# A change to a kernel

A Trainium2 kernel in raw Bass. Each change is traced through the code before it is run; then its result is given, and at the end why.

## The inputs

From the reference program:

~~~python
D_MODEL = 1024
BATCH = 1
SEQ = 256
DEPTH = 1
N_META = 16
N_HEADS = 8
HEAD_DIM = 64
ATTN_WIDTH = N_HEADS * HEAD_DIM
IDX_HEADS = 8
IDX_DIM = 64
TOPK_MAX = 256
Q_BLOCK = 64
CONV_CH = 512
CONV_WIDTH = 31
N_BUCKETS = 32
MAX_DISTANCE = 128
N_EXPERTS = 32
TOP_K_EXPERTS = 4
D_FF = 1024
SWIGLU_LIMIT = 7.0
SWIGLU_ALPHA = 1.702
EPS = 1e-6
IDX_SCALE = (IDX_DIM ** -0.5) * (IDX_HEADS ** -0.5)
COL_Q = ATTN_WIDTH
COL_K = ATTN_WIDTH
COL_V = ATTN_WIDTH
COL_IQ = IDX_HEADS * IDX_DIM
COL_IK = IDX_DIM
COL_IW = IDX_HEADS
COL_GLU = 2 * CONV_CH
COL_GATE = 2 * D_MODEL
SPLIT_POINTS = (COL_Q,
                COL_Q + COL_K,
                COL_Q + COL_K + COL_V,
                COL_Q + COL_K + COL_V + COL_IQ,
                COL_Q + COL_K + COL_V + COL_IQ + COL_IK,
                COL_Q + COL_K + COL_V + COL_IQ + COL_IK + COL_IW,
                COL_Q + COL_K + COL_V + COL_IQ + COL_IK + COL_IW + COL_GLU)
_drawn_inputs = setup_inputs
def setup_inputs(seed: int = 0) -> dict:
    key = jax.random.key(seed)
    ks = jax.random.split(key, 24)
    f32 = jnp.float32
    nrm = lambda k, shape, s: jax.random.normal(k, shape, f32) * s
    return {
        "x": nrm(ks[0], (BATCH, SEQ, D_MODEL), 1.0),
        "meta_tokens": nrm(ks[1], (N_META, D_MODEL), 1.0),
        "rel_bias": nrm(ks[2], (N_BUCKETS, N_HEADS), 0.5),
        "norm_mix": 1.0 + nrm(ks[3], (DEPTH, D_MODEL), 0.02),
        "w_in": nrm(ks[4], (DEPTH, D_MODEL, IN_COLS), D_MODEL ** -0.5),
        "b_gate": nrm(ks[5], (DEPTH, 2 * D_MODEL), 0.1),
        "w_attn_out": nrm(ks[6], (DEPTH, ATTN_WIDTH, D_MODEL), ATTN_WIDTH ** -0.5),
        "conv_w": nrm(ks[7], (DEPTH, CONV_WIDTH, CONV_CH), CONV_WIDTH ** -0.5),
        "conv_b": nrm(ks[8], (DEPTH, CONV_CH), 0.01),
        "conv_ln_g": 1.0 + nrm(ks[9], (DEPTH, CONV_CH), 0.02),
        "conv_ln_b": nrm(ks[10], (DEPTH, CONV_CH), 0.01),
        "w_conv_out": nrm(ks[11], (DEPTH, CONV_CH, D_MODEL), CONV_CH ** -0.5),
        "w_out": nrm(ks[12], (DEPTH, D_MODEL, D_MODEL), D_MODEL ** -0.5),
        "norm_ffn": 1.0 + nrm(ks[13], (DEPTH, D_MODEL), 0.02),
        "w_router": nrm(ks[14], (DEPTH, D_MODEL, N_EXPERTS), D_MODEL ** -0.5),
        "b_router": nrm(ks[15], (DEPTH, N_EXPERTS), 0.01),
        "w_up_gate": nrm(ks[16], (DEPTH, N_EXPERTS, D_MODEL, 2 * D_FF), D_MODEL ** -0.5),
        "b_up_gate": nrm(ks[17], (DEPTH, N_EXPERTS, 2 * D_FF), 0.01),
        "w_down": nrm(ks[18], (DEPTH, N_EXPERTS, D_FF, D_MODEL), D_FF ** -0.5),
        "b_down": nrm(ks[19], (DEPTH, N_EXPERTS, D_MODEL), 0.01),
        "norm_final": 1.0 + nrm(ks[20], (D_MODEL,), 0.02),
    }
def setup_inputs(seed=0):
    import zlib
    import numpy as np
    out = dict(_drawn_inputs(seed))
    spreads = {}
    factors = {'conv_b': 4.287,
     'conv_ln_g': 3.755,
     'conv_ln_b': 8.0,
     'b_router': 3.087,
     'b_up_gate': 8.0,
     'b_down': 8.0,
     'norm_final': 2.952}
    for name, (base, spread) in spreads.items():
        noise = np.random.default_rng([zlib.crc32(name.encode()), seed]).standard_normal(out[name].shape)
        drawn = base * np.exp(spread * noise) if base else spread * noise
        out[name] = __import__('jax').numpy.asarray(drawn.astype(out[name].dtype))
    for name, factor in factors.items():
        out[name] = (out[name] * factor).astype(out[name].dtype)
    return out
~~~

## The kernel

This version passes the check below. Parts that the changes do not touch are left out, as marked.

~~~python
from contextlib import ExitStack
import numpy as np
import concourse.bass as bass
from concourse import mybir
F32 = mybir.dt.float32
I32 = mybir.dt.int32
U32 = mybir.dt.uint32
ALU = mybir.AluOpType
ACT = mybir.ActivationFunctionType
AX_X = mybir.AxisListType.X
P = 128
META = 16
D = 1024
KD = D // P
SEQ = 256
QT = SEQ // P
T = META + SEQ
HEADS = 8
# ... lines 19 to 22 left out
CH = 512
CT = CH // P
TAPS = 31
NB = 32
E = 32
FF = 1024
CAP = 64
PASS_CAP = 2 * CAP
PASSES = SEQ // PASS_CAP
PAIRS = E // 2
# ... lines 33 to 37 left out
UNIT_COLS = 256
# ... lines 39 to 42 left out
FRONT = [("in", C_GLU + CH), ("in", C_GLU), ("in", C_GLU + CH + UNIT_COLS), ("in", C_GLU + UNIT_COLS),
# ... lines 44 to 48 left out
NF = len(FRONT)
# ... lines 50 to 55 left out
V_MIX, V_FFN, V_CB, V_LG, V_LB, V_BG = 0, 8, 16, 20, 24, 28
V_ROWS = 44
# ... lines 58 to 61 left out
def layer(nc, x, meta, rel_bias, norm_mix, w_in, b_gate, w_attn_out, conv_w, conv_b, ln_g, ln_b,
          w_conv_out, w_out, norm_ffn, w_router, b_router, w_ug, b_ug, w_down, b_down, norm_final,
          bucket_rows, out):
    with ExitStack() as ctx:
        def sb(name, shape, dt=F32):
            return ctx.enter_context(nc.sbuf_tensor(name, shape, dt))
        def sem(name):
            return ctx.enter_context(nc.semaphore(name))
        ring = sb("ring", [P, RING, SLOT])
        x_nat = sb("x_nat", [P, QT, D])
        gate_region = sb("gate_region", [P, 16 * SEQ])
        x_scaled = gate_region[:, 0:3 * D].rearrange("p (i n) -> p i n", i=3)
        meta_nat = gate_region[:, 3 * D:4 * D]
        gates = gate_region[:, :].rearrange("p (i n) -> p i n", i=16)
        h_scaled = gate_region[:, 0:2 * D].rearrange("p (i n) -> p i n", i=2)
# ... lines 77 to 92 left out
        bd_sb = qk_region[0:E, 2 * FF:2 * FF + D]
# ... lines 94 to 100 left out
        squares = pt_region[:, CT * SEQ:2 * CT * SEQ].rearrange("p (c t) -> p c t", c=CT)
# ... lines 102 to 109 left out
        conv = conv_region[:, :].rearrange("p (c t) -> p c t", c=CT)
# ... lines 111 to 122 left out
        give_more = [v_region[:, D:D + 2 * SEQ].rearrange("p (i n) -> p i n", i=QT), score[:, :, 0:SEQ]]
        give_more_t = pt_region[:, D:2 * D].rearrange("p (e c t) -> p e c t", e=2, c=2)
        ln_rows = glu_region[:, 0:2 * SEQ].rearrange("p (i t) -> p i t", i=2)
        ident = sb("ident", [P, P])
        ones = sb("ones", [P, P])
        mean_w = sb("mean_w", [P, P])
        before = sb("before", [P, P])
        number = sb("number", [P, P])
        eps_col = sb("eps_col", [P, 1])
        vec_rows = pt_region[0:V_ROWS, 1600:1600 + P]
        vec = sb("vec", [P, V_ROWS])
        cw_rows = pt_region[0:TAPS, 1088:1088 + CH]
        cw = sb("cw", [P, CT, TAPS])
# ... lines 136 to 140 left out
        stat = sb("stat", [P, 16])
        top8 = sb("top8", [P, QT, 8])
# ... lines 143 to 148 left out
        rlog = sb("rlog", [P, QT, E])
        ridx = sb("ridx", [P, QT, 8], U32)
        ridxf = sb("ridxf", [P, QT, 8])
        rexp = sb("rexp", [P, QT, 4])
        hot = sb("hot", [P, QT, 4, E])
        chosen = sb("chosen", [P, QT, E])
        combine_w = sb("combine_w", [P, QT, E])
        combine_t = sb("combine_t", [E, SEQ])
        place = sb("place", [P, QT, E * PASSES + 2])
        weight = sb("weight", [P, QT, E * PASSES + 2])
        counts = sb("counts", [P, 8])
        two_blocks = sb("two_blocks", [P, E * PASSES], I32)
        bodies = sb("bodies", [P, 1], I32)
        dram_toe = nc.dram_tensor("toeplitz_rows", (P, HEADS, NTOE), F32, kind="Internal").ap()
# ... lines 163 to 169 stand in the diff
        toe_stored = sem("toe_stored")
        toe_loaded = sem("toe_loaded")
        router_loaded = sem("router_loaded")
        ebias_loaded = sem("ebias_loaded")
        gfin_loaded = sem("gfin_loaded")
        slot_loaded = [sem(f"slot{i}_loaded") for i in range(RING)]
        unit_used = sem("unit_used")
# ... lines 177 to 179 left out
        dve_chain = sem("dve_chain")
        ss_ready = sem("ss_ready")
        root_ready = sem("root_ready")
        scaled_ready = sem("scaled_ready")
        vec_ps_ready = sem("vec_ps_ready")
        vec_ready = sem("vec_ready")
# ... lines 186 to 192 left out
        tile_dve = sem("tile_dve")
# ... lines 194 to 196 left out
        relu_ready = sem("relu_ready")
        relu_used = sem("relu_used")
        seen_ready = sem("seen_ready")
        bias_ready = sem("bias_ready")
        qk_ready = sem("qk_ready")
        logit_ready = sem("logit_ready")
# ... lines 203 to 206 left out
        attn_copied = sem("attn_copied")
        glu_ready = sem("glu_ready")
        conv_ready = sem("conv_ready")
        mean_ready = sem("mean_ready")
        centred_ready = sem("centred_ready")
        squares_ready = sem("squares_ready")
        var_ready = sem("var_ready")
        ln_root = sem("ln_root")
# ... lines 215 to 217 left out
        merged_ready = sem("merged_ready")
        h2_ps_ready = sem("h2_ps_ready")
        h2_ready = sem("h2_ready")
        hs_ready = sem("hs_ready")
        hst_ready = sem("hst_ready")
        hf_act = sem("hf_act")
        hf_dve = sem("hf_dve")
        rlog_ready = sem("rlog_ready")
# ... lines 226 to 231 stand in the diff
        pick_ready = sem("pick_ready")
        pick2_ready = sem("pick2_ready")
# ... lines 234 to 263 left out
        tiles += [("gate", i, 13 + i // 2, P * (i % 2)) for i in range(16)]
        first = {}
        for n, (kind, *_) in enumerate(tiles):
            first.setdefault(kind, n)
        NT = len(tiles)
        U_AO, U_CO, U_WO = 21, 23, 25
        def read_by(n):
            if n >= NT:
                return tile_dve, 4 + n - NT + 1
            dve = sum(k == "a" for k, *_ in tiles[:n + 1])
            return (tile_dve, dve) if tiles[n][0] == "a" else (tile_act, n + 1 - dve)
# ... lines 275 to 280 stand in the diff
                        sp.wait_ge(unit_used, u - RING + 1)
                    dst = ring[:, slot_of(u), :]
# ... lines 283 to 321 left out
        def _(pool):
# ... lines 323 to 349 left out
            for i in range(QT):
# ... lines 351 to 354 left out
                nc.gpsimd.tensor_tensor(probs[i], probs[i], left_out, ALU.add).then_inc(bias_ready, 1)
        CONSTS = 13
        @block.scalar
        def _(act):
            chain = [0]
            def link(ins):
                chain[0] += 1
# ... lines 362 to 370 stand in the diff
                act.dma_start(cw_rows, conv_w).then_inc(cw_loaded, 16)
                act.wait_ge(zeroed, 6)
                act.dma_start(rel_sb[0:NB, :], rel_bias).then_inc(rel_loaded, 16)
# ... lines 374 to 381 stand in the diff
                                     accum_out=stat[0:n, i:i + 1]).then_inc(ss_ready, 1)
            act.wait_ge(ss_ready, 3)
            act.wait_ge(zeroed, 6)
            nc.scalar.activation(stat[:, 3:5], stat[:, 0:2], ACT.Sqrt, scale=1.0 / D,
                                 bias=eps_col[:]).then_inc(root_ready, 1)
            nc.scalar.activation(stat[0:META, 5:6], stat[0:META, 2:3], ACT.Sqrt, scale=1.0 / D,
                                 bias=eps_col[0:META]).then_inc(root_ready, 1)
            act.wait_ge(vec_ready, 2)
            for k in range(4):
                act.wait_ge(xt_ready, k + 1)
                nc.scalar.activation(hn[:, k, :], ps[k][:, 0:T], ACT.Copy,
                                     scale=vec[:, V_MIX + k:V_MIX + k + 1]).then_inc(hn_act, 1)
# ... lines 394 to 405 left out
            def read_tile(n):
                kind, i, _, _ = tiles[n]
                bank = ps[n % 4]
                act.wait_ge(tile_ready, n + 1)
                if kind == "g":
                    if i >= 2:
                        act.wait_ge(tile_dve, i - 1)
                    ins = nc.scalar.activation(glu_sig[:, i % 2, :], bank[:, 0:T], ACT.Sigmoid)
                elif kind == "iq":
                    ins = nc.scalar.copy(iq[:, i, :], bank[:, 0:SEQ])
                elif kind == "ik" and i == 0:
                    act.wait_ge(pool_done, CONSTS)
                    nc.scalar.copy(ik_half[0:64, 0, :], bank[0:64, 0:T]).then_inc(idx_ready, 1)
                    ins = nc.scalar.copy(iw_t[64:72, :], bank[64:72, META:T])
                elif kind == "ik":
                    ins = nc.scalar.copy(ik_half[64:128, 1, :], bank[64:128, 0:T])
                elif kind == "q":
                    ins = nc.scalar.copy(q_t[:, i, :], bank[:, 0:SEQ])
                elif kind == "k":
                    nc.scalar.copy(k_half[0:64, 2 * i, :], bank[0:64, 0:T]).then_inc(idx_ready, 1)
                    ins = nc.scalar.copy(k_half[64:128, 2 * i + 1, :], bank[64:128, 0:T])
                elif kind == "v":
                    ins = nc.scalar.copy(v_sb[0:KEYN[i], i, :], bank[0:KEYN[i], :])
                else:
                    if i == 0:
                        act.wait_ge(hn_dve, 4)
                    ins = nc.scalar.activation(gates[:, i, :], bank[:, 0:SEQ], ACT.Sigmoid,
                                               bias=vec[:, V_BG + i:V_BG + i + 1])
                ins.then_inc(tile_act, 1)
# ... lines 435 to 448 left out
            def softmax_exp(i):
                act.wait_ge(max_ready, i + 1)
                for h in range(HEADS):
                    nc.scalar.activation(probs[i][:, h, :], probs[i][:, h, :], ACT.Exp,
                                         bias=sneg[:, i, h:h + 1],
                                         accum_out=ssum[:, i, h:h + 1]).then_inc(exp_ready, 1)
            def copy_probs(i):
# ... lines 456 to 459 left out
                for r, (s, g) in enumerate(groups):
                    act.wait_ge(attn_ps_ready, r0 + r + 1)
                    nc.scalar.copy(probs_t[0:KEYN[s], s, 4 * g:4 * g + 4, :],
                                   ps[4 + (r0 + r) % 4][0:KEYN[s], :].rearrange("p (h q) -> p h q", h=4)
                                   ).then_inc(attn_copied, 1)
                r = r0 + len(groups)
# ... lines 466 to 492 stand in the diff
            act.dma_start(bu_sb, b_ug).then_inc(ebias_loaded, 16)
            act.dma_start(bd_sb, b_down).then_inc(ebias_loaded, 16)
            for i in range(QT):
                act.wait_ge(h2_ready, 2 * i + 2)
                if i == 0:
# ... lines 498 to 506 stand in the diff
                                     scale=vec[:, V_FFN + k:V_FFN + k + 1]).then_inc(hf_act, 1)
            act.wait_ge(rmax_ready, 1)
# ... lines 509 to 515 stand in the diff
            act.wait_ge(plan_ready, 1)
            n_bodies = act.value_load(bodies[0:1, 0:1], min_val=PAIRS // 2,
                                      max_val=PASSES * PAIRS // 2)
            for signal in (sig_ready[1], actt_ready[1], givet_ready[1], y_act, y_more_act):
                act.sem_inc(signal, 1)
# ... lines 521 to 564 left out
            nc.scalar.activation(stat[:, 8:10], stat[:, 6:8], ACT.Sqrt, scale=1.0 / D,
                                 bias=eps_col[:]).then_inc(fin_root, 1)
        @block.vector
        def _(dve):
            chain = [0]
            def link(ins, behind=0):
                chain[0] += 1
# ... lines 572 to 582 stand in the diff
                n = P if i < QT else META
# ... lines 584 to 589 stand in the diff
                                        ALU.mult).then_inc(hn_dve, 1)
            dve.wait_ge(pool_done, CONSTS)
            for n, (kind, i, _, _) in enumerate(tiles):
                if kind == "a":
                    dve.wait_ge(tile_ready, n + 1)
                    dve.wait_ge(tile_act, i + 1)
                    nc.vector.tensor_tensor(glu[:, i, TAPS - 1:], ps[n % 4][:, 0:T], glu_sig[:, i % 2, :],
                                            ALU.mult).then_inc(tile_dve, 1)
# ... lines 598 to 609 left out
            for r in range(TOPK // 8):
                for i in range(QT):
                    link(nc.vector.max(top8[:, i, :], score[:, i, 0:SEEN[i]]), behind=1)
                for i in range(QT):
                    link(nc.vector.match_replace(score[:, i, 0:SEEN[i]], top8[:, i, :],
                                                 score[:, i, 0:SEEN[i]], TAKEN), behind=1)
            link(nc.vector.tensor_scalar(ssum[:, 0, :], iw[:, 0, :], 0.0, None, ALU.mult))
# ... lines 617 to 627 stand in the diff
                                                          vec[:, V_CB + c:V_CB + c + 1], ALU.mult, ALU.add)
                        else:
# ... lines 630 to 636 stand in the diff
                for h in range(HEADS):
                    m = QT * HEADS + i * HEADS + h
                    dve.wait_ge(qk_ready, m + 1)
                    nc.vector.scalar_tensor_tensor(
                        out=probs[i][:, h, :], in0=ps[4 + m % 4][:, 0:w], scalar=DH ** -0.5,
                        in1=probs[i][:, h, :], op0=ALU.mult, op1=ALU.add).then_inc(logit_ready, 1)
                dve.wait_ge(logit_ready, HEADS * (i + 1))
                link(nc.vector.tensor_reduce(smax[:, i, :], probs[i], AX_X, ALU.max))
                nc.vector.tensor_scalar(sneg[:, i, :], smax[:, i, :], -1.0, None, ALU.mult).then_inc(max_ready, 1)
            def softmax_scale(i):
                dve.wait_ge(exp_ready, HEADS * (i + 1))
                link(nc.vector.reciprocal(srec[:, i, :], ssum[:, i, :]))
# ... lines 649 to 675 stand in the diff
                    dve.wait_ge(tile_ready, n + 1)
                    if half == 0:
                        dve.wait_ge(tile_act, NT - 4)
                        nc.vector.tensor_tensor(merged[:, k, :], ps[n % 4][:, 0:SEQ], gates[:, k, :],
                                                ALU.mult).then_inc(tile_dve, 1)
                    else:
                        nc.vector.tensor_tensor(gates[:, KD + k, :], ps[n % 4][:, 0:SEQ],
                                                gates[:, KD + k, :], ALU.mult).then_inc(tile_dve, 1)
                        dve.wait_ge(tile_dve, 4 + KD + k + 1)
# ... lines 685 to 698 stand in the diff
                dve.wait_ge(hst_ready, k // 2 + 1)
                dve.wait_ge(hf_act, k // 2 + 1)
                nc.vector.tensor_scalar(hf[:, k, :], ps[k // 2][:, SEQ:2 * SEQ],
                                        vec[:, V_FFN + k:V_FFN + k + 1], None, ALU.mult).then_inc(hf_dve, 1)
# ... lines 703 to 752 stand in the diff
                        nc.vector.tensor_scalar(
                            dst[:, i, e * CAP:(e + 1) * CAP], number[:, q * CAP:(q + 1) * CAP],
                            place[:, i, bass.ds(pair_expert + e, 1)],
                            weight[:, i, bass.ds(pair_expert + e, 1)] if weighted else None,
                            ALU.is_equal, *([ALU.mult] if weighted else [])).then_inc(signal, 1)
# ... lines 758 to 763 left out
            def copy_picked(dst, q, value):
                dve.wait_ge(gather_ready[q], value)
                for j, src in enumerate((t0_ps, t1_ps)):
                    g_ffn = vec[:, V_FFN + 4 * j:V_FFN + 4 * j + 4].unsqueeze(2).broadcast_to([P, 4, P])
                    nc.vector.tensor_tensor(dst[:, 4 * j:4 * j + 4, :],
# ... lines 769 to 784 stand in the diff
            def expert(g, b, e, blocks):
# ... lines 786 to 843 left out
            for i in range(QT):
                for c in range(2):
                    part = h2[:, i, c * 512:(c + 1) * 512]
                    nc.vector.tensor_tensor(part, acc[2 * i + c][:, :], part, ALU.add).then_inc(sum_ready, 1)
# ... lines 848 to 853 stand in the diff
        @block.tensor
        def _(pe):
            mm = nc.tensor.matmul
# ... lines 857 to 859 left out
            for c in range(CT):
# ... lines 861 to 871 stand in the diff
            pe.wait_ge(rel_loaded, 32)
# ... lines 873 to 878 left out
            def front_unit(u, n, kk=KD):
                pe.wait_ge(slot_loaded[slot_of(u)], 16 * (loads_before(u) + 1))
                return ring[:, slot_of(u), 0:kk * n].rearrange("p (k n) -> p k n", k=kk)
            used = [0]
            def project(n):
                kind, i, u, c = tiles[n]
                if n >= 4:
                    pe.wait_ge(*read_by(n - 4))
                bank = ps[n % 4]
                if kind == "v":
                    ws = [front_unit(u + j, UNIT_COLS) for j in range(2)]
                    for j, w in enumerate(ws):
                        for k in range(KD):
                            ins = mm(bank[0:KEYN[i], j * UNIT_COLS:(j + 1) * UNIT_COLS],
                                     hn[:, k, KEY0[i]:KEY0[i] + KEYN[i]], w[:, k, :],
                                     start=(k == 0), stop=(k == KD - 1))
                elif kind == "ik":
                    w = front_unit(u, C_GLU - C_IK)
                    rows = slice(0, 72) if i == 0 else slice(64, 128)
                    cols = slice(0, 72) if i == 0 else slice(0, 64)
                    for k in range(KD):
                        ins = mm(bank[rows, 0:T], w[:, k, cols], hn[:, k, :], start=(k == 0), stop=(k == KD - 1))
                else:
                    w = front_unit(u, UNIT_COLS)
                    t0 = 0 if kind in ("g", "a", "k") else META
                    for k in range(KD):
                        ins = mm(bank[:, 0:T - t0], w[:, k, c:c + P], hn[:, k, t0:T],
                                 start=(k == 0), stop=(k == KD - 1))
                ins.then_inc(tile_ready, 1)
                nxt = tiles[n + 1][2] if n + 1 < NT else U_AO
                if nxt != u:
                    pe.wait_ge(tile_ready, n + 1)
                    pe.sem_inc(unit_used, nxt - u)
# ... lines 912 to 920 left out
            for m in range(QT * HEADS):
                i, h = divmod(m, HEADS)
                if m >= 4:
                    pe.wait_ge(relu_ready, m - 3)
                mm(ps[4 + m % 4][:, 0:SEEN[i]], iq[:, h // 2, i * P:(i + 1) * P], ik_half[:, h % 2, 0:SEEN[i]],
# ... lines 926 to 964 stand in the diff
                        if r >= 4:
                            pe.wait_ge(attn_copied, r - 3)
# ... lines 967 to 982 left out
            for half, (u, src) in enumerate(((U_AO, attn), (U_CO, conv))):
                ws = [front_unit(u + j, D, 2) for j in range(2)]
# ... lines 985 to 988 left out
                for k in range(KD):
                    n = NT + half * KD + k
                    pe.wait_ge(*read_by(n - 4))
                    for q in range(4):
                        ins = mm(ps[n % 4][:, 0:SEQ], ws[q // 2][:, q % 2, k * P:(k + 1) * P], src[:, q, :],
                                 start=(q == 0), stop=(q == 3))
# ... lines 995 to 1019 stand in the diff
            for i in range(QT):
                o = ps[4][:, i * E:(i + 1) * E]
# ... lines 1022 to 1024 left out
            ins.then_inc(rlog_ready, 1)
            pe.wait_ge(choice_ready, 1)
            mm(ps[5][:, 0:E], before[:], chosen[:, 0, :], start=True, stop=True)
# ... lines 1028 to 1043 stand in the diff
                        ins = mm((t0_ps, t1_ps)[k // 4][:, (k % 4) * P:(k % 4 + 1) * P],
                                 h_scaled[:, i, k * P:(k + 1) * P], pick[q][:, i, :],
                                 start=(i == 0), stop=(i == QT - 1))
# ... lines 1047 to 1052 stand in the diff
                                     max_val=PASSES * PAIRS // 2)
            def unit(g, b, j):
# ... lines 1055 to 1057 left out
            def count_on(signal, before):
                pe.wait_ge(signal, before)
# ... lines 1060 to 1211 left out
~~~

## The check

Each version is built for the chip and then run in the instruction-level simulator with its race detector on. The run must end, and the outputs must be finite and agree with the reference within bounds. A version can fail by a data race, a semaphore race, a deadlock, NaN or inf, wrong values, a read of memory that it has not written, or a refusal by the build. The simulator fills memory that was never written with NaN and refuses most reads of bytes that still belong to an earlier tile.

## Change 1, to the kernel above

~~~diff
--- before.py
+++ after.py
@@ -163,7 +163,8 @@
         ps = [ctx.enter_context(nc.psum_tensor(f"bank{i}", [P, 512], F32)) for i in range(8)]
         acc = ps[0:4]
         gate_ps, up_ps, t0_ps, t1_ps = ps[4:8]
-        x_loaded = sem("x_loaded")
+        x_loaded = [sem(f"x{i}_loaded") for i in range(QT)]
+        meta_loaded = sem("meta_loaded")
         vecs_loaded = sem("vecs_loaded")
         cw_loaded = sem("cw_loaded")
         rel_loaded = sem("rel_loaded")
@@ -226,6 +227,9 @@
         rmax_ready = sem("rmax_ready")
         rexp_ready = sem("rexp_ready")
         choice_ready = sem("choice_ready")
+        weight_ready = sem("weight_ready")
+        weight_ps_ready = sem("weight_ps_ready")
+        give_zeroed = sem("give_zeroed")
         place_ps_ready = sem("place_ps_ready")
         ct_ready = sem("ct_ready")
         plan_ready = sem("plan_ready")
@@ -275,6 +279,8 @@
         block = ctx.enter_context(nc.Block())
         @block.sync
         def _(sp):
+            for i in range(QT):
+                sp.dma_start(x_nat[:, i, :], x[i * P:(i + 1) * P, :]).then_inc(x_loaded[i], 16)
             with nc.allow_non_contiguous_dma(reason="rows of the packed vectors and of the weights"):
                 for u, (kind, c) in enumerate(FRONT):
                     if u >= RING:
@@ -362,9 +368,7 @@
                 ins.then_inc(act_chain, 1)
                 act.wait_ge(act_chain, chain[0])
             with nc.allow_non_contiguous_dma(reason="small vectors"):
-                for i in range(QT):
-                    act.dma_start(x_nat[:, i, :], x[i * P:(i + 1) * P, :]).then_inc(x_loaded, 16)
-                act.dma_start(meta_nat[0:META, :], meta).then_inc(x_loaded, 16)
+                act.dma_start(meta_nat[0:META, :], meta).then_inc(meta_loaded, 16)
                 for r, n, v in ((V_MIX, 8, norm_mix), (V_FFN, 8, norm_ffn), (V_CB, 4, conv_b),
                                 (V_LG, 4, ln_g), (V_LB, 4, ln_b), (V_BG, 16, b_gate)):
                     act.dma_start(vec_rows[r:r + n, :], v.rearrange("(k p) -> k p", p=P)).then_inc(vecs_loaded, 16)
@@ -374,8 +378,8 @@
                 act.dma_start(bucket_sb, bucket_rows).then_inc(rel_loaded, 16)
                 act.dma_start(wr_sb[:], w_router.rearrange("(k p) n -> p k n", p=P)).then_inc(router_loaded, 16)
                 act.dma_start(br_sb[:], b_router.rearrange("(a n) -> a n", a=1)).then_inc(router_loaded, 16)
-            act.wait_ge(x_loaded, 48)
-            for i in range(3):
+            for i in (2, 0, 1):
+                act.wait_ge(x_loaded[i] if i < QT else meta_loaded, 16)
                 rows = x_nat[:, i, :] if i < QT else meta_nat[0:META, :]
                 n = P if i < QT else META
                 nc.scalar.activation(x_scaled[0:n, i, :], rows, ACT.Square,
@@ -466,27 +470,26 @@
                 act.wait_ge(attn_ps_ready, r + 1)
                 nc.scalar.copy(attn[:, :, i * P:(i + 1) * P],
                                ps[4 + r % 4][:, :].rearrange("p (c q) -> p c q", c=HP)).then_inc(attn_copied, 1)
-            for n in range(first["gate"], first["gate"] + 4):
-                read_tile(n)
-            softmax_exp(0)
-            for n in range(first["gate"] + 4, first["gate"] + 8):
-                read_tile(n)
-            softmax_exp(1)
-            for n in range(first["gate"] + 8, first["gate"] + 12):
-                read_tile(n)
+            def read_gates(i0, i1):
+                for n in range(first["gate"] + i0, first["gate"] + i1):
+                    read_tile(n)
+            read_gates(0, 4)
             act.wait_ge(centred_ready, 1)
             nc.scalar.activation(squares, centred, ACT.Square).then_inc(squares_ready, 1)
-            read_tile(first["gate"] + 12)
+            read_gates(4, 6)
             act.wait_ge(var_ready, 1)
             nc.scalar.activation(ln_rows[:, 0, :], ps[5][:, 0:SEQ], ACT.Sqrt,
                                  bias=eps_col[:]).then_inc(ln_root, 1)
+            read_gates(6, 10)
+            softmax_exp(0)
             act.wait_ge(normed_ready, 1)
             for c in range(CT):
                 nc.scalar.activation(swish[:, c, :], centred[:, c, :], ACT.Sigmoid,
                                      scale=vec[:, V_LG + c:V_LG + c + 1],
                                      bias=vec[:, V_LB + c:V_LB + c + 1]).then_inc(swish_ready, 1)
-            for n in range(first["gate"] + 13, NT):
-                read_tile(n)
+            read_gates(10, 14)
+            softmax_exp(1)
+            read_gates(14, 16)
             copy_probs(0)
             copy_probs(1)
             act.wait_ge(logit_ready, QT * HEADS)
@@ -498,9 +501,9 @@
                     act.wait_ge(merged_ready, 2 * KD)
                 nc.scalar.activation(h_scaled[:, i, :], h2[:, i, :], ACT.Square,
                                      accum_out=stat[:, 6 + i:7 + i]).then_inc(ss_ready, 1)
-            act.wait_ge(ss_ready, 5)
-            nc.scalar.activation(stat[:, 8:10], stat[:, 6:8], ACT.Sqrt, scale=1.0 / D,
-                                 bias=eps_col[:]).then_inc(root_ready, 1)
+                act.wait_ge(ss_ready, 4 + i)
+                nc.scalar.activation(stat[:, 8 + i:9 + i], stat[:, 6 + i:7 + i], ACT.Sqrt, scale=1.0 / D,
+                                     bias=eps_col[:]).then_inc(root_ready, 1)
             for k in range(0, KD, 2):
                 act.wait_ge(hst_ready, k // 2 + 1)
                 nc.scalar.activation(hf[:, k, :], ps[k // 2][:, 0:SEQ], ACT.Copy,
@@ -509,7 +512,7 @@
             for i in range(QT):
                 nc.scalar.activation(rexp[:, i, :], top8[:, i, 0:4], ACT.Exp, bias=stat[:, 10 + i:11 + i],
                                      accum_out=stat[:, 12 + i:13 + i]).then_inc(rexp_ready, 1)
-            act.wait_ge(ct_ready, 1)
+            act.wait_ge(rlog_ready, 1)
             with nc.allow_non_contiguous_dma(reason="one row for every partition"):
                 act.dma_start(gfin, norm_final.rearrange("(a n) -> a n", a=1).broadcast_to([P, D])
                               ).then_inc(gfin_loaded, 16)
@@ -572,11 +575,9 @@
                 ins.then_inc(dve_chain, 1)
                 if chain[0] > behind:
                     dve.wait_ge(dve_chain, chain[0] - behind)
-            dve.wait_ge(vec_ps_ready, 1)
-            nc.vector.tensor_copy(vec[:], ps[7][:, 0:V_ROWS]).then_inc(vec_ready, 1)
-            nc.vector.tensor_copy(cw[:], ps[6][:, 0:CT * TAPS].rearrange("p (c j) -> p c j", c=CT)
-                                  ).then_inc(vec_ready, 1)
             dve.wait_ge(root_ready, 2)
+            for signal in (meta_loaded, *x_loaded):
+                dve.wait_ge(signal, 16)
             link(nc.vector.reciprocal(stat[:, 6:8], stat[:, 3:5]))
             link(nc.vector.reciprocal(stat[0:META, 8:9], stat[0:META, 5:6]))
             for i in range(3):
@@ -584,6 +585,11 @@
                 rows = x_nat[:, i, :] if i < QT else meta_nat[0:META, :]
                 nc.vector.tensor_scalar(x_scaled[0:n, i, :], rows, stat[0:n, 6 + i:7 + i], None,
                                         ALU.mult).then_inc(scaled_ready, 1)
+            dve.wait_ge(vec_ps_ready, 1)
+            nc.vector.tensor_copy(vec[:], ps[7][:, 0:V_ROWS]).then_inc(vec_ready, 1)
+            nc.vector.tensor_copy(cw[:], ps[6][:, 0:CT * TAPS].rearrange("p (c j) -> p c j", c=CT)
+                                  ).then_inc(vec_ready, 1)
+            dve.wait_ge(vec_ready, 2)
             for k in range(4, KD):
                 dve.wait_ge(xt_ready, k + 1)
                 nc.vector.tensor_scalar(hn[:, k, :], ps[k][:, 0:T], vec[:, V_MIX + k:V_MIX + k + 1], None,
@@ -617,11 +623,9 @@
             for i in range(QT):
                 nc.vector.tensor_scalar(seen_bias[:, i, 0:SEEN[i]], score[:, i, 0:SEEN[i]],
                                         0.5 * TAKEN, FAR, ALU.is_gt, ALU.mult).then_inc(seen_ready, 1)
-            def convolve(c0, c1):
-                n = c1 - c0
-                link(nc.vector.memset(stat[:, 15:16], 0.0))
+            def convolve():
                 for j in range(TAPS):
-                    for c in range(c0, c1):
+                    for c in range(CT):
                         src = glu[:, c, META + j:META + j + SEQ]
                         if j == 0:
                             ins = nc.vector.tensor_scalar(conv[:, c, :], src, cw[:, c, 0:1],
@@ -630,7 +634,7 @@
                             ins = nc.vector.scalar_tensor_tensor(
                                 out=conv[:, c, :], in0=src, scalar=cw[:, c, j:j + 1],
                                 in1=conv[:, c, :], op0=ALU.mult, op1=ALU.add)
-                        link(ins, behind=n - 1)
+                        link(ins, behind=CT - 1)
             def softmax_logits(i):
                 w = SEEN[i]
                 dve.wait_ge(bias_ready, i + 1)
@@ -649,27 +653,28 @@
                 nc.vector.tensor_tensor(probs[i], probs[i],
                                         srec[:, i, :].unsqueeze(2).broadcast_to([P, HEADS, SEEN[i]]),
                                         ALU.mult).then_inc(prob_ready, 1)
-            convolve(0, 2)
-            softmax_logits(0)
-            softmax_logits(1)
-            convolve(2, 4)
-            link(nc.vector.memset(stat[:, 15:16], 0.0))
+            convolve()
             nc.vector.memset(stat[:, 15:16], 0.0).then_inc(conv_ready, 1)
-            softmax_scale(0)
-            softmax_scale(1)
             dve.wait_ge(mean_ready, 1)
+            dve.wait_ge(conv_ready, 1)
+            dve.wait_ge(bias_ready, 1)
             nc.vector.tensor_tensor(centred, conv, ps[4][:, 0:SEQ].unsqueeze(1).broadcast_to([P, CT, SEQ]),
                                     ALU.subtract).then_inc(centred_ready, 1)
+            softmax_logits(0)
             dve.wait_ge(ln_root, 1)
             link(nc.vector.reciprocal(ln_rows[:, 1, :], ln_rows[:, 0, :]))
+            dve.wait_ge(squares_ready, 1)
             nc.vector.tensor_tensor(centred, centred, ln_rows[:, 1, :].unsqueeze(1).broadcast_to([P, CT, SEQ]),
                                     ALU.mult).then_inc(normed_ready, 1)
+            softmax_logits(1)
             dve.wait_ge(normed_ready, 1)
             for c in range(CT):
                 link(nc.vector.tensor_scalar(conv[:, c, :], centred[:, c, :], vec[:, V_LG + c:V_LG + c + 1],
-                                             vec[:, V_LB + c:V_LB + c + 1], ALU.mult, ALU.add))
+                                             vec[:, V_LB + c:V_LB + c + 1], ALU.mult, ALU.add), behind=CT)
+            softmax_scale(0)
             dve.wait_ge(swish_ready, CT)
             nc.vector.tensor_tensor(conv, conv, swish, ALU.mult).then_inc(conv_out_ready, 1)
+            softmax_scale(1)
             for half in range(2):
                 for k in range(KD):
                     n = NT + half * KD + k
@@ -685,14 +690,19 @@
                         nc.vector.tensor_tensor(merged[:, k, :], merged[:, k, :], gates[:, KD + k, :],
                                                 ALU.add).then_inc(merged_ready, 2)
             dve.wait_ge(attn_copied, 12)
-            dve.wait_ge(h2_ps_ready, 1)
-            for i in range(QT):
+            for e in range(2):
+                nc.vector.memset(give_more[e], 0.0).then_inc(give_zeroed, 1)
+            for i in range(QT):
+                if i == 0:
+                    dve.wait_ge(h2_ps_ready, 1)
+                else:
+                    dve.wait_ge(unit_used, NF)
                 for c in range(2):
                     nc.vector.tensor_tensor(h2[:, i, c * 512:(c + 1) * 512], ps[4 + 2 * i + c][:, :],
                                             x_nat[:, i, c * 512:(c + 1) * 512], ALU.add).then_inc(h2_ready, 1)
-            dve.wait_ge(root_ready, 3)
-            link(nc.vector.reciprocal(stat[:, 6:8], stat[:, 8:10]))
-            for i in range(QT):
+                dve.wait_ge(root_ready, 3 + i)
+                link(nc.vector.reciprocal(stat[:, 6 + i:7 + i], stat[:, 8 + i:9 + i]))
+                dve.wait_ge(h2_ready, 2 * i + 2)
                 nc.vector.tensor_scalar(h_scaled[:, i, :], h2[:, i, :], stat[:, 6 + i:7 + i], None,
                                         ALU.mult).then_inc(hs_ready, 1)
             for k in range(1, KD, 2):
@@ -703,50 +713,31 @@
             dve.wait_ge(rlog_ready, 1)
             link(nc.vector.tensor_copy(rlog[:], ps[4][:, 0:QT * E].rearrange("p (i e) -> p i e", i=QT)))
             for i in range(QT):
-                link(nc.vector.max(top8[:, i, :], rlog[:, i, :]))
-                link(nc.vector.max_index(ridx[:, i, :], top8[:, i, :], rlog[:, i, :]))
-                link(nc.vector.tensor_scalar(stat[:, 10 + i:11 + i], top8[:, i, 0:1], -1.0, None, ALU.mult))
-            nc.vector.tensor_copy(ridxf[:], ridx[:]).then_inc(rmax_ready, 1)
-            dve.wait_ge(rmax_ready, 1)
+                link(nc.vector.max(top8[:, i, :], rlog[:, i, :]), behind=1)
+            nc.vector.tensor_scalar(stat[:, 10:12], top8[:, :, 0], -1.0, None, ALU.mult).then_inc(rmax_ready, 1)
+            for i in range(QT):
+                link(nc.vector.max_index(ridx[:, i, :], top8[:, i, :], rlog[:, i, :]), behind=1)
+            link(nc.vector.memset(counts[:, 7:8], 0.0))
+            link(nc.vector.tensor_copy(ridxf[:], ridx[:]))
+            link(nc.vector.tensor_tensor(
+                hot[:], number[:, 0:E].unsqueeze(1).unsqueeze(1).broadcast_to([P, QT, 4, E]),
+                ridxf[:, :, 0:4].unsqueeze(3).broadcast_to([P, QT, 4, E]), ALU.is_equal))
+            nc.vector.tensor_reduce(chosen[:], hot[:].rearrange("p i j e -> p i e j"), AX_X,
+                                    ALU.add).then_inc(choice_ready, 1)
             dve.wait_ge(rexp_ready, QT)
             link(nc.vector.reciprocal(stat[:, 14:16], stat[:, 12:14]))
-            for i in range(QT):
-                for j in range(4):
-                    link(nc.vector.tensor_scalar(hot[:, i, j, :], number[:, 0:E], ridxf[:, i, j:j + 1], None,
-                                                 ALU.is_equal), behind=3)
-            link(nc.vector.memset(counts[:, 7:8], 0.0))
-            for i in range(QT):
-                link(nc.vector.tensor_scalar(rexp[:, i, :], rexp[:, i, :], stat[:, 14 + i:15 + i], None, ALU.mult))
-                link(nc.vector.tensor_reduce(chosen[:, i, :], hot[:, i].rearrange("p j e -> p e j"), AX_X, ALU.add))
-                link(nc.vector.tensor_scalar(combine_w[:, i, :], hot[:, i, 0, :], rexp[:, i, 0:1], None, ALU.mult))
-                for j in range(1, 4):
-                    link(nc.vector.scalar_tensor_tensor(
-                        out=combine_w[:, i, :], in0=hot[:, i, j, :], scalar=rexp[:, i, j:j + 1],
-                        in1=combine_w[:, i, :], op0=ALU.mult, op1=ALU.add))
-            nc.vector.memset(counts[:, 6:7], 0.0).then_inc(choice_ready, 1)
+            link(nc.vector.tensor_tensor(rexp[:], rexp[:], stat[:, 14:16].unsqueeze(2).broadcast_to([P, QT, 4]),
+                                         ALU.mult))
+            dve.wait_ge(choice_ready, 1)
+            link(nc.vector.tensor_tensor(hot[:], hot[:], rexp[:].unsqueeze(3).broadcast_to([P, QT, 4, E]),
+                                         ALU.mult))
+            nc.vector.tensor_reduce(combine_w[:], hot[:].rearrange("p i j e -> p i e j"), AX_X,
+                                    ALU.add).then_inc(weight_ready, 1)
             dve.wait_ge(place_ps_ready, 1)
-            link(nc.vector.tensor_copy(combine_t[:], ps[6][0:E, 0:SEQ]))
-            nc.vector.memset(counts[:, 6:7], 0.0).then_inc(ct_ready, 1)
             where = ps[5][:, 0:QT * E].rearrange("p (i e) -> p i e", i=QT)
             link(nc.vector.scalar_tensor_tensor(out=place[:, :, 0:E], in0=where, scalar=1.0, in1=chosen[:],
                                                 op0=ALU.add, op1=ALU.mult))
             link(nc.vector.tensor_scalar(place[:, :, 0:E], place[:, :, 0:E], -1.0, None, ALU.add))
-            for q in range(1, PASSES):
-                link(nc.vector.tensor_scalar(place[:, :, q * E:(q + 1) * E], place[:, :, 0:E],
-                                             -float(q * PASS_CAP), None, ALU.add))
-            for q in range(PASSES):
-                link(nc.vector.tensor_copy(weight[:, :, q * E:(q + 1) * E], combine_w[:]))
-            per_expert = ps[5][:, QT * E:(QT + 1) * E]
-            link(nc.vector.tensor_reduce(counts[:, 0:1], per_expert, AX_X, ALU.max))
-            link(nc.vector.tensor_scalar(counts[:, 4:5], counts[:, 0:1], float(PASS_CAP),
-                                         float(PAIRS // 2), ALU.is_gt, ALU.mult))
-            for q in range(PASSES):
-                link(nc.vector.tensor_scalar(two_blocks[:, q * E:(q + 1) * E], per_expert,
-                                             float(q * PASS_CAP + CAP), None, ALU.is_gt))
-            link(nc.vector.tensor_scalar(bodies[:], counts[:, 4:5], float(PAIRS // 2), None, ALU.add))
-            dve.wait_ge(gfin_loaded, 16)
-            nc.vector.memset(counts[:, 6:7], 0.0).then_inc(plan_ready, 1)
-            dve.wait_ge(plan_ready, 1)
             def one_hot(pair_expert, q, dst, weighted, signal):
                 for i in range(QT):
                     for e in range(2):
@@ -769,16 +760,32 @@
                                             src[:, :].rearrange("p (k n) -> p k n", k=4), g_ffn,
                                             ALU.mult).then_inc(picked_ready[q], 1)
             plan_pick(0, 0, 0)
+            per_expert = ps[5][:, QT * E:(QT + 1) * E]
+            link(nc.vector.tensor_reduce(counts[:, 0:1], per_expert, AX_X, ALU.max))
+            link(nc.vector.tensor_scalar(counts[:, 4:5], counts[:, 0:1], float(PASS_CAP),
+                                         float(PAIRS // 2), ALU.is_gt, ALU.mult))
+            for q in range(PASSES):
+                link(nc.vector.tensor_scalar(two_blocks[:, q * E:(q + 1) * E], per_expert,
+                                             float(q * PASS_CAP + CAP), None, ALU.is_gt), behind=1)
+            link(nc.vector.tensor_scalar(bodies[:], counts[:, 4:5], float(PAIRS // 2), None, ALU.add))
+            nc.vector.memset(counts[:, 6:7], 0.0).then_inc(plan_ready, 1)
+            dve.wait_ge(weight_ps_ready, 1)
+            nc.vector.tensor_copy(combine_t[:], ps[6][0:E, 0:SEQ]).then_inc(ct_ready, 1)
             copy_picked(picked[:, 0], 0, 1)
-            for e in range(2):
-                for i in range(QT):
-                    link(nc.vector.memset(give_more[e][:, i, :], 0.0))
+            for q in range(1, PASSES):
+                link(nc.vector.tensor_scalar(place[:, :, q * E:(q + 1) * E], place[:, :, 0:E],
+                                             -float(q * PASS_CAP), None, ALU.add), behind=1)
+            for q in range(PASSES):
+                link(nc.vector.tensor_copy(weight[:, :, q * E:(q + 1) * E], combine_w[:]), behind=1)
+            link(nc.vector.memset(counts[:, 7:8], 0.0))
+            dve.wait_ge(plan_ready, 1)
             for signal, n in ((pick2_ready, 1), (give2_ready, 1), (picked_ready[1], 1), (gate_read[1], 1),
                               (clipped[0], 2), (clipped[1], 2), (act_ready[0], 1), (act_ready[1], 1),
                               (y_dve, 1), (y_more_dve, 1)):
                 dve.sem_inc(signal, n)
             n_bodies = dve.value_load(bodies[0:1, 0:1], min_val=PAIRS // 2,
                                       max_val=PASSES * PAIRS // 2)
+            dve.wait_ge(give_zeroed, 2)
             def count_on(signal, before, n):
                 dve.wait_ge(signal, before)
                 dve.sem_inc(signal, n)
@@ -848,6 +855,7 @@
             dve.wait_ge(fin_root, 1)
             nc.vector.reciprocal(stat[:, 6:8], stat[:, 8:10]).then_inc(sum_ready, 1)
             dve.wait_ge(sum_ready, 5)
+            dve.wait_ge(gfin_loaded, 16)
             for i in range(QT):
                 nc.vector.scalar_tensor_tensor(out=x_nat[:, i, :], in0=h2[:, i, :], scalar=stat[:, 6 + i:7 + i],
                                                in1=gfin, op0=ALU.mult, op1=ALU.mult).then_inc(fin_ready, 1)
@@ -861,11 +869,12 @@
                 nc.tensor.transpose(ps[6][:, c * TAPS:(c + 1) * TAPS], cw_rows[:, c * P:(c + 1) * P],
                                     ident[0:TAPS, 0:TAPS])
             nc.tensor.transpose(ps[7][:, 0:V_ROWS], vec_rows, ident[0:V_ROWS, 0:V_ROWS]).then_inc(vec_ps_ready, 1)
-            pe.wait_ge(scaled_ready, 3)
             for k in range(KD):
                 if k >= 6:
                     pe.wait_ge(vec_ready, 2)
                 for i, (t0, n) in enumerate(((META, P), (META + P, P), (0, META))):
+                    if k == 0:
+                        pe.wait_ge(scaled_ready, i + 1)
                     ins = nc.tensor.transpose(ps[k][:, t0:t0 + n], x_scaled[0:n, i, k * P:(k + 1) * P],
                                               ident[0:n, 0:n])
                 ins.then_inc(xt_ready, 1)
@@ -926,39 +935,40 @@
                    start=True, stop=True).then_inc(qk_ready, 1)
             for n in range(first["q"], first["gate"]):
                 project(n)
+            gate0 = first["gate"]
+            for i in range(4):
+                project(gate0 + i)
+            pe.wait_ge(conv_ready, 1)
+            pe.wait_ge(relu_ready, QT * HEADS)
+            for c in range(CT):
+                ins = mm(ps[4][:, 0:SEQ], mean_w[:], conv[:, c, :], start=(c == 0), stop=(c == CT - 1))
+            ins.then_inc(mean_ready, 1)
+            project(gate0 + 4)
+            pe.wait_ge(squares_ready, 1)
+            for c in range(CT):
+                ins = mm(ps[5][:, 0:SEQ], mean_w[:], squares[:, c, :], start=(c == 0), stop=(c == CT - 1))
+            ins.then_inc(var_ready, 1)
+            project(gate0 + 5)
             pe.wait_ge(tile_act, first["k"] + 4 - 4)
             pe.wait_ge(idx_ready, 5)
+            pe.wait_ge(centred_ready, 1)
             for j in range(QT * HEADS):
                 m = QT * HEADS + j
                 i, h = divmod(j, HEADS)
-                if j < 4:
-                    pe.wait_ge(relu_ready, m - 3)
-                else:
+                if j == 1:
+                    pe.wait_ge(ln_root, 1)
+                if j >= 4:
                     pe.wait_ge(logit_ready, j - 3)
                 mm(ps[4 + m % 4][:, 0:SEEN[i]], q_t[:, h // 2, i * P:(i + 1) * P], k_half[:, h, 0:SEEN[i]],
                    start=True, stop=True).then_inc(qk_ready, 1)
                 if j % 2:
-                    project(first["gate"] + j // 2)
-            for n in range(first["gate"] + 8, first["gate"] + 12):
-                project(n)
-            pe.wait_ge(conv_ready, 1)
-            pe.wait_ge(logit_ready, QT * HEADS)
-            for c in range(CT):
-                ins = mm(ps[4][:, 0:SEQ], mean_w[:], conv[:, c, :], start=(c == 0), stop=(c == CT - 1))
-            ins.then_inc(mean_ready, 1)
-            project(first["gate"] + 12)
-            pe.wait_ge(squares_ready, 1)
-            for c in range(CT):
-                ins = mm(ps[5][:, 0:SEQ], mean_w[:], squares[:, c, :], start=(c == 0), stop=(c == CT - 1))
-            ins.then_inc(var_ready, 1)
-            for n in range(first["gate"] + 13, NT):
-                project(n)
+                    project(gate0 + 6 + j // 2)
+            for i in range(14, 16):
+                project(gate0 + i)
             def attend(i):
                 r0 = 0 if i == 0 else 5
                 pe.wait_ge(prob_ready, i + 1)
-                if i == 0:
-                    pe.wait_ge(ln_root, 1)
-                    pe.wait_ge(centred_ready, 1)
+                pe.wait_ge(logit_ready, QT * HEADS)
                 r = r0
                 for s in range(2 + i):
                     for half in range(2):
@@ -995,25 +1005,29 @@
                     ins.then_inc(tile_ready, 1)
                 pe.wait_ge(tile_ready, NT + (half + 1) * KD)
                 pe.sem_inc(unit_used, 2)
-            for k in range(KD):
-                w = front_unit(U_WO + k // 2, D, 2)
-                pe.wait_ge(merged_ready, 2 * (k + 1))
-                for i in range(QT):
+            pe.wait_ge(attn_copied, 12)
+            ws = [front_unit(U_WO + j, D, 2) for j in range(KD // 2)]
+            for i in range(QT):
+                for k in range(KD):
+                    if i == 0:
+                        pe.wait_ge(merged_ready, 2 * (k + 1))
                     for c in range(2):
                         ins = mm(ps[4 + 2 * i + c][:, :], merged[:, k, i * P:(i + 1) * P],
-                                 w[:, k % 2, c * 512:(c + 1) * 512], start=(k == 0), stop=(k == KD - 1))
-                if k % 2:
-                    ins.then_inc(unit_used, 1)
-            pe.wait_ge(unit_used, NF)
-            pe.sem_inc(h2_ps_ready, 1)
-            pe.wait_ge(hs_ready, QT)
-            for k in range(0, KD, 2):
-                for kk in range(2):
-                    for i in range(QT):
-                        c0 = kk * SEQ + i * P
-                        ins = nc.tensor.transpose(ps[k // 2][:, c0:c0 + P],
-                                                  h_scaled[:, i, (k + kk) * P:(k + kk + 1) * P], ident[:])
-                ins.then_inc(hst_ready, 1)
+                                 ws[k // 2][:, k % 2, c * 512:(c + 1) * 512], start=(k == 0), stop=(k == KD - 1))
+                    if i == 1 and k % 2:
+                        ins.then_inc(unit_used, 1)
+                    elif k == KD - 1:
+                        ins.then_inc(h2_ps_ready, 1)
+            for i in range(QT):
+                pe.wait_ge(hs_ready, i + 1)
+                if i == 0:
+                    pe.wait_ge(tile_dve, 4 + 2 * KD)
+                for k in range(KD):
+                    c0 = (k % 2) * SEQ + i * P
+                    ins = nc.tensor.transpose(ps[k // 2][:, c0:c0 + P], h_scaled[:, i, k * P:(k + 1) * P],
+                                              ident[:])
+                    if i == 1 and k % 2:
+                        ins.then_inc(hst_ready, 1)
             pe.wait_ge(router_loaded, 32)
             pe.wait_ge(hf_act, 4)
             pe.wait_ge(hf_dve, 4)
@@ -1028,16 +1042,11 @@
             mm(ps[5][:, E:2 * E], ones[:], chosen[:, 0, :], start=True, stop=False)
             mm(ps[5][:, E:2 * E], before[:], chosen[:, 1, :], start=False, stop=True)
             mm(ps[5][:, 2 * E:3 * E], ones[:], chosen[:, 0, :], start=True, stop=False)
-            mm(ps[5][:, 2 * E:3 * E], ones[:], chosen[:, 1, :], start=False, stop=True)
+            mm(ps[5][:, 2 * E:3 * E], ones[:], chosen[:, 1, :], start=False, stop=True).then_inc(place_ps_ready, 1)
+            pe.wait_ge(weight_ready, 1)
             for i in range(QT):
                 ins = nc.tensor.transpose(ps[6][0:E, i * P:(i + 1) * P], combine_w[:, i, :], ident[:])
-            ins.then_inc(place_ps_ready, 1)
-            pe.wait_ge(ct_ready, 1)
-            pe.wait_ge(ebias_loaded, 32)
-            for i in range(QT):
-                for c in range(2):
-                    mm(acc[2 * i + c][:, :], combine_t[:, i * P:(i + 1) * P], bd_sb[:, c * 512:(c + 1) * 512],
-                       start=True, stop=False, skip_group_check=True)
+            ins.then_inc(weight_ps_ready, 1)
             def gather(q):
                 for k in range(KD):
                     for i in range(QT):
@@ -1047,6 +1056,12 @@
                 ins.then_inc(gather_ready[q], 1)
             pe.wait_ge(pick_ready, 6)
             gather(0)
+            pe.wait_ge(ct_ready, 1)
+            pe.wait_ge(ebias_loaded, 32)
+            for i in range(QT):
+                for c in range(2):
+                    mm(acc[2 * i + c][:, :], combine_t[:, i * P:(i + 1) * P], bd_sb[:, c * 512:(c + 1) * 512],
+                       start=True, stop=False, skip_group_check=True)
             for signal in (gather_ready[1], actt_ps_ready[1], givet_ps_ready[1]):
                 pe.sem_inc(signal, 1)
             n_bodies = pe.value_load(bodies[0:1, 0:1], min_val=PAIRS // 2,
~~~

### Trace

**Step 1. Hunks in order.**
- `x_loaded` becomes one semaphore per x tile; `meta_loaded` is added.
- `weight_ready`, `weight_ps_ready` and `give_zeroed` are new.
- x loads move from `act` to `sp`. The ACT squares run in order 2, 0, 1.
- ACT gate reads are interleaved with layer norm and softmax through `read_gates`.
- The second norm's Sqrt is done per i. The `gfin` load now waits on `rlog_ready`.
- DVE: `vec`/`cw` copies move after the x scaling; `convolve()` covers all four c; softmax is interleaved; `give_more` is zeroed early.
- DVE: h2 is formed per i, and the router section is rewritten. `combine_t` is copied after `plan_pick(0, 0, 0)`.
- PE: transposes wait per tile, gates/mean/var/qk are reordered, the `w_out` loop runs i outermost, and hs transposes go per i.
- PE: `place_ps_ready` and `weight_ps_ready` are split, and `gather(0)` moves ahead of the `ct_ready` wait.

**Step 2. Front loads.** `sp` increments `x_loaded[i]` by 16 per DMA and ACT waits for 16 on each. One DMA per semaphore means a full count is unambiguous. DVE also waits for all three. PE tile i waits `scaled_ready` i+1, and DVE scales 0, 1, 2 in that order. The third trip reads META rows written under count 3. This closes.

**Step 3. vec copies.** PE at k=6 waits `vec_ready` 2 before reusing `ps[6]`. DVE copies `vec` after scaling, and scaling needs only `root_ready`, which does not depend on `vec`. No cycle arises. The added `dve.wait_ge(vec_ready, 2)` covers DVE's own read of `vec`.

**Step 4. Can the middle section deadlock?**
- PE projects gates 0..3, then waits `conv_ready`. DVE supplies it after `convolve()`.
- PE makes the mean in `ps[4]`. DVE waits `mean_ready` and writes `centred`. ACT, having read gates 0..3, makes the squares.
- PE projects gate 4 (gate 0 is read), waits `squares_ready`, makes var in `ps[5]`, and projects gate 5. ACT reads 4 and 5, then makes `ln_root`.
- PE j=0 writes `ps[4]` after `centred_ready`; j=1 writes `ps[5]` after `ln_root`. Gates 6..9 come at j=1, 3, 5, 7, and ACT reads them before `softmax_exp(0)`.
- The middle trip j=8 waits `logit_ready` 5, which `softmax_logits(0)` gives. The last trip j=15 waits 12 and projects gate 13, needing gate 9 read. Gates 14 and 15 need 10 and 11.

All orders advance.

**Step 5. conv_ready.** The last taps go by `link(ins, behind=CT - 1)`, so three may be outstanding when the unlinked memset raises `conv_ready`. Does that cover them? VectorE's queue is strict FIFO, and `link` itself already counts on increments arriving in issue order. The later memset's increment therefore stands behind the taps. This is a thinner guarantee than before, but no failure follows from the printed lines alone.

**Step 6. Affine and scales.** `behind=CT` leaves four affine writes loose, but `softmax_scale(0)` has a full link on the reciprocal before `conv, conv, swish`. Closed.

**Step 7. w_out and h2.** `ps[4]` and `ps[5]` close at i=0, k=7 with `h2_ps_ready`. PE then writes `ps[6]` and `ps[7]` while DVE reads 4 and 5, which are different banks. At i=1 four increments are added to `unit_used`. `U_WO` is 25, so the sum is 29; the FRONT list is partly left out, but the earlier code waited on the same NF after the same four increments. The hs transposes into `ps[0..3]` wait `tile_dve` 4+16, DVE's last tile read. Closed.

**Step 8. Router top8.** The lines are `link(nc.vector.max(top8[:, i, :], rlog[:, i, :]), behind=1)` for i=0, 1, and then `nc.vector.tensor_scalar(stat[:, 10:12], top8[:, :, 0], ...)`. Take the chain at N after the `rlog` copy.
- max 0 makes N+1 and the wait is for N.
- max 1 makes N+2 and the wait is for N+1.
- The tensor_scalar comes next and reads `top8[:, 1, 0]`, which max 1 writes.

Is anything waiting for N+2? The next wait, after max_index 0, is for N+2, but it stands behind the reader. The old link was full. The Trainium skill's VectorE page says that the DRAIN does not make a same-engine read after write safe: with no semaphore, the next op can read stale data. FIFO issue is no defence here. This is an unordered write and read of `top8[:, 1, :]`.

**Step 9. Rest of the router.** max_index 1 reads `top8[:, 1, :]` after the N+2 wait, so it is safe. `ridx` is drained by the full link on the memset. `hot` is full-linked, and the in-place multiply waits `choice_ready`, so the reduce has read it. PE reads `chosen` after `choice_ready`. `combine_w` is read after `weight_ready`.

**Step 10. Bank 6.** `gate_ps, up_ps, t0_ps, t1_ps = ps[4:8]`, so `t0_ps` is `ps[6]`.
- PE order: transposes into `ps[6][0:E, 0:256]`, inc `weight_ps_ready`, wait `pick_ready` 6, `gather(0)`, and only then wait `ct_ready` 1.
- `gather` with k=0 writes `t0_ps[:, 0:128]`, and k=3 writes columns 384..511. That is the same bank and the same bytes.
- DVE order: `plan_pick(0, 0, 0)`, the counts, `two_blocks`, `bodies`, wait `weight_ps_ready`, then `tensor_copy(combine_t[:], ps[6][0:E, 0:SEQ])`.

Does anything hold gather until that copy is done? `pick_ready` is raised by one-hot work ahead of the copy. The body of `plan_pick` is partly left out, but it is issued before the copy and cannot stand for its completion. Previously the `ct_ready` wait preceded `gather(0)`; now it follows. Between the picks and the copy, DVE has several fully linked ops, so PE is likely to be in gather before or during the copy. The PSUM page adds that a TensorE write and a VectorE read of one bank and quadrant at once raise a collision. The bytes would also be wrong: `combine_t` would hold gathered h.

**Step 11. Remaining places.** The bias matmuls into `acc` come after `ct_ready`. `place` for q=1 and `weight` are filled before the loop and drained by the full link on the memset. `value_load` follows `plan_ready`. `gfin_loaded` is waited before the final op. Whether `gfin` overlays a live buffer is on left-out lines.

**Step 12. Weighing.** Two unordered pairs exist. The first met is max 1 against the tensor_scalar on `top8`, and it stands in program text on every schedule. The second, `gather(0)` against the `combine_t` copy in `ps[6]`, has no ordering line either and could corrupt values too. The race detector should report a race before any output is compared. A data race is the forecast.

Verdict before the run: it fails with a data race (chance of passing: 4 in 100).

### Result

The version failed with a data race.

~~~text
RaceCondition: Single-core race (core 0)
READ(top8) without proper synchronization with prior op WRITE(top8) which is DVE instruction #264, but this READ is only synchronized with DVE instructions through #263.
Prior Instruction I-2062 : DVE Max wait:S[dve_chain]>=171 out=[dt.float32@top8_set+8:[[16, 128], [1, 8]]] in=[dt.float32@rlog_set+32:[[64, 128], [1, 32]]]  update:S[dve_chain]++1
Current Instruction I-2064 : DVE TensorScalarPtr wait:S[dve_chain]>=172 out=[dt.float32@stat_set+10:[[16, 128], [1, 2]]] in=[dt.float32@top8_set:[[16, 128], [8, 2]], -1] op0=AluOpType.mult reverse0=False op1=AluOpType.bypass reverse1=False apply_transpose=False is_tensor_scalar_addr=False is_scalar_tensor_tensor=False is_tensor_tensor_scan=False negate_second_output=False  update:S[rmax_ready]++1
~~~

## Trying a fix

Step 8 found it: DVE #264 is max 1, the reader waits for `dve_chain` 172, and that covers #263 only. The reader needs 173, so `behind` must be 0 at i=1. Step 10's `ps[6]` overwrite is mended too: `ct_ready` must hold `gather(0)`.

~~~diff
--- before.py
+++ after.py
@@ -714,5 +714,5 @@
             link(nc.vector.tensor_copy(rlog[:], ps[4][:, 0:QT * E].rearrange("p (i e) -> p i e", i=QT)))
             for i in range(QT):
-                link(nc.vector.max(top8[:, i, :], rlog[:, i, :]), behind=1)
+                link(nc.vector.max(top8[:, i, :], rlog[:, i, :]), behind=QT - 1 - i)
             nc.vector.tensor_scalar(stat[:, 10:12], top8[:, :, 0], -1.0, None, ALU.mult).then_inc(rmax_ready, 1)
             for i in range(QT):
@@ -1056,6 +1056,6 @@
                 ins.then_inc(gather_ready[q], 1)
             pe.wait_ge(pick_ready, 6)
+            pe.wait_ge(ct_ready, 1)
             gather(0)
-            pe.wait_ge(ct_ready, 1)
             pe.wait_ge(ebias_loaded, 32)
             for i in range(QT):
~~~

The wait after max 1 becomes 173, so the negation reads finished rows. `gather(0)` now follows the `combine_t` copy. No cycle arises: DVE raises `ct_ready` before `copy_picked` waits for the gather, and the copy needs only `weight_ps_ready`, which PE raises earlier. The remaining risk lies after the router: the left-out body of `plan_pick` may read `weight` before it is filled, and the region under `gfin` is not printed. A pass is likely. Chance of passing: 80 in 100.

The patched version passed the check.

The run confirms that the message's race is gone and that holding `gather(0)` behind `ct_ready` makes no deadlock; the patched version was not run on a chip. The first hunk cures the fault with one stronger wait. The second hunk was not tested alone. It gives up the overlap of `gather(0)` with the counting work and the `combine_t` copy, but the gather still precedes the `ebias_loaded` wait and bias matmuls.

## Why change 1 failed

The Trainium skill's VectorE page gives the rule: the DRAIN does not make a same-engine read after write safe, so a wait or an explicit drain is needed. Before the change, a full `link` after each `max` of the router section supplied it.

For step 10's bank the rule is that a matmul may overwrite PSUM only after the last read of it. The `ct_ready` wait ahead of `gather(0)` did that before.

On a chip a stale read of `top8` is likely: the page reports such reads between other consecutive Vector instructions, not for this pair.

The trace in hindsight. Step 8 decided it, and the waits it lists match the message.

Step 10 has one false detail: "k=3 writes columns 384..511. That is the same bank and the same bytes." The bank is shared, but the copy reads columns 0..255, so only k=0 and k=1 overlap it; k=3 does not.

Its second fault stands on the printed order: `gather(0)` preceded the `ct_ready` wait, and the copy that raises `ct_ready` reads `ps[6]`. The first run stopped earlier and did not test it; the patched version orders the two. That step leaned on `plan_pick`, which is partly left out, for what raises `pick_ready`.

The patched version keeps the code of step 5, the `gfin` load of step 11 and the call of `plan_pick`, and its pass settles the doubts about them for the simulator only.

To carry over. When a full chain wait in a loop is loosened with `behind`, check the instructions after the loop up to the next wait that covers its last trips: one that reads what those trips wrote needs a wait on them or an explicit drain before it. When a matmul group is moved ahead of a wait, check that the wait did not protect a PSUM bank the group overwrites.
